# A change to a kernel

A Trainium2 kernel in raw Bass for eight cores. Each change is traced through the code before it is run; then its result is given, and at the end why.

## The inputs

From the reference program:

~~~python
D_MODEL = 1024
BATCH = 4
SEQ = 8192
DEPTH = 1
N_META = 16
ATT_HEAD_DIM = 128
ATT_HEADS = D_MODEL // ATT_HEAD_DIM
ATT_WIDTH = ATT_HEADS * ATT_HEAD_DIM
LRU_WIDTH = D_MODEL
LRU_BLOCK_DIM = 64
LRU_BLOCKS = LRU_WIDTH // LRU_BLOCK_DIM
MIX_WIDTH = ATT_WIDTH + LRU_WIDTH
IN_WIDTH = 4 * ATT_WIDTH + 2 * LRU_WIDTH
CONV_WIDTH = 4
LRU_C = 8.0
Q_BLOCK = 128
RMS_EPS = 1e-6
def setup_inputs(seed: int = 0) -> dict:
    key = jax.random.key(seed)
    ks = jax.random.split(key, 16)
    f32 = jnp.float32
    x = jax.random.normal(ks[0], (BATCH, SEQ, D_MODEL), f32)
    meta_tokens = jax.random.normal(ks[1], (N_META, D_MODEL), f32)
    pre_g = 1.0 + 0.02 * jax.random.normal(ks[2], (DEPTH, D_MODEL), f32)
    post_g = 1.0 + 0.02 * jax.random.normal(ks[3], (DEPTH, D_MODEL), f32)
    w_in = jax.random.normal(ks[4], (DEPTH, D_MODEL, IN_WIDTH), f32) * D_MODEL ** -0.5
    w_out = jax.random.normal(ks[5], (DEPTH, MIX_WIDTH, D_MODEL), f32) * MIX_WIDTH ** -0.5
    att_out_g = 1.0 + 0.02 * jax.random.normal(ks[6], (DEPTH, ATT_WIDTH), f32)
    lru_out_g = 1.0 + 0.02 * jax.random.normal(ks[7], (DEPTH, LRU_WIDTH), f32)
    conv_w = jax.random.normal(ks[8], (DEPTH, CONV_WIDTH, LRU_WIDTH), f32) * CONV_WIDTH ** -0.5
    conv_b = 0.1 * jax.random.normal(ks[9], (DEPTH, LRU_WIDTH), f32)
    gate_a_w = jax.random.normal(ks[10], (DEPTH, LRU_BLOCKS, LRU_BLOCK_DIM, LRU_BLOCK_DIM), f32) * LRU_BLOCK_DIM ** -0.5
    gate_a_b = 0.1 * jax.random.normal(ks[11], (DEPTH, LRU_WIDTH), f32)
    gate_x_w = jax.random.normal(ks[12], (DEPTH, LRU_BLOCKS, LRU_BLOCK_DIM, LRU_BLOCK_DIM), f32) * LRU_BLOCK_DIM ** -0.5
    gate_x_b = 0.1 * jax.random.normal(ks[13], (DEPTH, LRU_WIDTH), f32)
    a_c = jax.random.uniform(ks[14], (DEPTH, LRU_WIDTH), f32, 0.9, 0.999)
    a0 = a_c ** (1.0 / LRU_C)
    lru_lambda = jnp.log(a0) - jnp.log1p(-a0)
    return {"x": x, "meta_tokens": meta_tokens, "pre_g": pre_g, "post_g": post_g,
            "w_in": w_in, "w_out": w_out, "att_out_g": att_out_g, "lru_out_g": lru_out_g,
            "conv_w": conv_w, "conv_b": conv_b, "gate_a_w": gate_a_w, "gate_a_b": gate_a_b,
            "gate_x_w": gate_x_w, "gate_x_b": gate_x_b, "lru_lambda": lru_lambda}
~~~

## The kernel

This version passes the check below. Parts that the changes do not touch are left out, as marked.

~~~python
import numpy as np
import ml_dtypes
from contextlib import ExitStack
import concourse.bass as bass
import concourse.mybir as mybir
from concourse.bass_utils import run_bass_kernel_spmd
F32 = mybir.dt.float32
BF16 = mybir.dt.bfloat16
AF = mybir.ActivationFunctionType
ALU = mybir.AluOpType
D = 1024
NCH = 8
H = 8
N_META = 16
EPS = 1e-6
NV = 88
QSCALE = float(1.0 / np.sqrt(128.0))
def build(SEQ):
    NQ = SEQ // 256
    assert NQ % 8 == 0
    NG = NQ // 4
    NBK = 2 * NQ + 1
    TOK = NBK * 128
    MYT = NQ * 128
    tiles = [(b0, min(4, NBK - b0)) for b0 in range(0, NBK, 4)]
    NT = len(tiles)
    nc = bass.Bass("TRN2", target_bir_lowering=False)
    pe, act, dve, pool, sp = nc.tensor, nc.scalar, nc.vector, nc.gpsimd, nc.sync
    def sem(name):
        return nc.alloc_semaphore(name=name)
    xs_d = nc.dram_tensor("xs", [TOK, D], F32, kind="ExternalInput").ap()
    win_d = nc.dram_tensor("w_in", [D, 6 * D], F32, kind="ExternalInput").ap()
    wout_d = nc.dram_tensor("w_out", [2 * D, D], F32, kind="ExternalInput").ap()
    vecs_d = nc.dram_tensor("vecs", [128, NV], F32, kind="ExternalInput").ap()
    pg_d = nc.dram_tensor("pg_bc", [128, D], F32, kind="ExternalInput").ap()
    gw_d = nc.dram_tensor("gatew", [128, 2, NCH, 128], F32, kind="ExternalInput").ap()
    cbf_d = nc.dram_tensor("cbf", [128, 3, 128], BF16, kind="ExternalInput").ap()
    cf_d = nc.dram_tensor("cf32", [128, 2, 128], F32, kind="ExternalInput").ap()
    km_d = nc.dram_tensor("kmask", [128, 3], F32, kind="ExternalInput").ap()
    tm_d = nc.dram_tensor("tmask", [128, 256], F32, kind="ExternalInput").ap()
    y_d = nc.dram_tensor("y", [MYT, D], F32, kind="ExternalOutput").ap()
    KTs = nc.dram_tensor("KTs", [H, 128, TOK], BF16).ap()
    Vs = nc.dram_tensor("Vs", [H, TOK, 128], BF16).ap()
    As = nc.dram_tensor("As", [H, 128, MYT], BF16).ap()
    Qs = nc.dram_tensor("Qs", [H, 128, MYT], BF16).ap()
    Gs = nc.dram_tensor("Gs", [H, 128, MYT], BF16).ap()
    Ls = nc.dram_tensor("Ls", [NCH, 128, MYT], BF16).ap()
    win_v = win_d.rearrange("(c p) n -> p c n", p=128)
    wout_v = wout_d.rearrange("(c p) n -> p c n", p=128)
    Hq = nc.dram_tensor("Hq", [128, MYT], BF16).ap()
    prg_d = nc.dram_tensor("prg_bc", [128, D], F32, kind="ExternalInput").ap()
    vecs = nc.alloc_sbuf_tensor("vecs_s", [128, NV], F32)
    der = nc.alloc_sbuf_tensor("der_s", [128, 48], F32)
    cbf = nc.alloc_sbuf_tensor("cbf_s", [128, 3, 128], BF16)
    km = nc.alloc_sbuf_tensor("km_s", [128, 3], F32)
    tm = nc.alloc_sbuf_tensor("tm_s", [128, 256], F32)
    cst = nc.alloc_sbuf_tensor("cst_s", [128, 8], F32)
    onesb = nc.alloc_sbuf_tensor("onesb_s", [128, 2], BF16)
    rl = nc.alloc_sbuf_tensor("rl_s", [128, NQ], F32)
    ra = nc.alloc_sbuf_tensor("ra_s", [128, NQ], F32)
    tmp8 = nc.alloc_sbuf_tensor("tmp8_s", [128, 64], F32)
# ... lines 62 to 65 left out
    def agh(h):
        return der[:, 40 + h:41 + h]
    def conv_b(c):
        return vecs[:, 24 + c:25 + c]
    def conv_w(c, j):
        return vecs[:, 56 + c * 4 + j:57 + c * 4 + j]
    def s1(c):
        return der[:, c:c + 1]
    def s2(c):
        return der[:, 8 + c:9 + c]
    def hba(c):
        return der[:, 16 + c:17 + c]
    def hbx(c):
        return der[:, 24 + c:25 + c]
    def lgh(c):
        return der[:, 32 + c:33 + c]
    def my_blocks(b0, nb):
        return [bi for bi in range(nb) if (b0 + bi) % 2 == 0 and (b0 + bi) >= 2]
# ... lines 84 to 87 left out
    def const_sp():
        sp.dma_start(out=vecs[:], in_=vecs_d[:, :]).then_inc(s_ld0, 16)
        sp.dma_start(out=cbf[:], in_=cbf_d[:, :, :]).then_inc(s_ld0, 16)
        sp.dma_start(out=km[:], in_=km_d[:, :]).then_inc(s_ld0, 16)
        sp.dma_start(out=tm[:], in_=tm_d[:, :]).then_inc(s_ld0, 16)
    def const_pool():
        pool.memset(cst[:, 0:1], 1.0).then_inc(s_cst, 1)
        pool.memset(cst[:, 1:2], -0.5).then_inc(s_cst, 1)
        pool.memset(onesb[:], 1.0).then_inc(s_cst, 1)
        pool.wait_ge(s_cst, 3)
    def const_act():
        act.wait_ge(s_ld0, 64)
        act.activation(out=tmp8[:, 0:8], in_=vecs[:, 48:56], func=AF.Exp, scale=-1.0).then_inc(s_tmp8, 1)
        act.wait_ge(s_tmp8, 1)
        act.activation(out=tmp8[:, 8:16], in_=tmp8[:, 0:8], func=AF.Ln, bias=1.0).then_inc(s_tmp8, 1)
    def const_dve():
        dve.wait_ge(s_ld0, 64)
        dve.wait_ge(s_tmp8, 2)
        dve.tensor_scalar(out=der[:, 0:8], in0=tmp8[:, 8:16], scalar1=-4.0, scalar2=None, op0=ALU.mult).then_inc(s_der, 1)
        dve.tensor_scalar(out=der[:, 8:16], in0=tmp8[:, 8:16], scalar1=4.0, scalar2=None, op0=ALU.mult).then_inc(s_der, 1)
        dve.tensor_scalar(out=der[:, 16:32], in0=vecs[:, 32:48], scalar1=0.5, scalar2=None, op0=ALU.mult).then_inc(s_der, 1)
        dve.tensor_scalar(out=der[:, 32:40], in0=vecs[:, 16:24], scalar1=0.5, scalar2=None, op0=ALU.mult).then_inc(s_der, 1)
        dve.tensor_scalar(out=der[:, 40:48], in0=vecs[:, 8:16], scalar1=0.5, scalar2=None, op0=ALU.mult).then_inc(s_der, 1)
    const_sp()
    const_pool()
    const_act()
    const_dve()
    with ExitStack() as es:
        Wb = es.enter_context(nc.sbuf_tensor("Wb", [128, NCH, 6 * D], BF16))
        prg = es.enter_context(nc.sbuf_tensor("prg", [128, D], F32))
        GW = es.enter_context(nc.sbuf_tensor("GW", [128, 2, NCH, 128], BF16))
        Dg = es.enter_context(nc.sbuf_tensor("Dg", [128, NCH, 4, 128], BF16))
        xt = [es.enter_context(nc.sbuf_tensor(f"xt{i}", [128, D], F32)) for i in range(2)]
        ss = es.enter_context(nc.sbuf_tensor("ss", [128, 2, 3], F32))
        ub = [es.enter_context(nc.sbuf_tensor(f"ub{i}", [128, D], BF16)) for i in range(2)]
        uTs = [es.enter_context(nc.sbuf_tensor(f"uT{i}", [128, NCH, 4, 128], BF16)) for i in range(2)]
        kst = [es.enter_context(nc.sbuf_tensor(f"kst{i}", [128, 512], BF16)) for i in range(2)]
        vst = [es.enter_context(nc.sbuf_tensor(f"vst{i}", [128, 4, 128], BF16)) for i in range(2)]
        qst = [es.enter_context(nc.sbuf_tensor(f"qst{i}", [128, 256], BF16)) for i in range(2)]
        gst = [es.enter_context(nc.sbuf_tensor(f"gst{i}", [128, 256], BF16)) for i in range(2)]
        lst = [es.enter_context(nc.sbuf_tensor(f"lst{i}", [128, 256], BF16)) for i in range(2)]
        gt = es.enter_context(nc.sbuf_tensor("gt", [128, 256], F32))
        tgt = es.enter_context(nc.sbuf_tensor("tgt", [128, 256], F32))
        Gsg = es.enter_context(nc.sbuf_tensor("Gsg", [128, 4, 256], F32))
        xlb = es.enter_context(nc.sbuf_tensor("xlb", [128, NCH, 4 + 512], BF16))
        xc = es.enter_context(nc.sbuf_tensor("xc", [128, 512], F32))
        xcb = es.enter_context(nc.sbuf_tensor("xcb", [128, 512], BF16))
        trt = es.enter_context(nc.sbuf_tensor("trt", [128, 512], F32))
        tit = es.enter_context(nc.sbuf_tensor("tit", [128, 512], F32))
        tht = es.enter_context(nc.sbuf_tensor("tht", [128, 512], F32))
        At = es.enter_context(nc.sbuf_tensor("At", [128, 4, 512], F32))
        Vt = es.enter_context(nc.sbuf_tensor("Vt", [128, 4, 512], F32))
        T1 = es.enter_context(nc.sbuf_tensor("T1", [128, 4, 512], F32))
        Hc = [es.enter_context(nc.sbuf_tensor(f"Hc{i}", [128, 512], F32)) for i in range(2)]
        carry = es.enter_context(nc.sbuf_tensor("carry", [128, NCH], F32))
        hs2 = es.enter_context(nc.sbuf_tensor("hs2", [128, 256], F32))
        sqa = [es.enter_context(nc.sbuf_tensor(f"sqa{i}", [128, 256], F32)) for i in range(2)]
        sqs = es.enter_context(nc.sbuf_tensor("sqs", [128, 256], BF16))
        TP = es.enter_context(nc.psum_tensor("TP", [128, NCH, 128], BF16))
        PX = es.enter_context(nc.psum_tensor("PX", [128, 512], F32))
        PK = es.enter_context(nc.psum_tensor("PK", [128, 512], F32))
        PV = es.enter_context(nc.psum_tensor("PV", [128, 512], F32))
        PQ = es.enter_context(nc.psum_tensor("PQ", [128, 512], F32))
        PC = es.enter_context(nc.psum_tensor("PC", [128, 512], F32))
        PR = es.enter_context(nc.psum_tensor("PR", [128, 512], F32))
        PI = es.enter_context(nc.psum_tensor("PI", [128, 512], F32))
# ... lines 154 to 162 left out
        s_ub = sem("ub")
        s_tr = sem("tr")
        s_uT = sem("uT")
        s_px = sem("px")
        s_pq = sem("pq")
        s_pk = sem("pk")
        s_pga = sem("pga")
        s_pc = sem("pc")
        s_pv = sem("pvf")
        s_pgl = sem("pgl")
        s_pr = sem("pr")
        s_pi = sem("pi")
        s_xlb = sem("xlb")
        s_qev = sem("qev")
        s_kev = sem("kev")
        s_vev = sem("vev")
        s_ga = sem("ga")
        s_gmul = sem("gmul")
        s_tail = sem("tail")
        s_xc = sem("xc")
        s_xcb = sem("xcb")
        s_tgl = sem("tgl")
        s_gsg = sem("gsg")
        s_tr2 = sem("tanh_r")
        s_ti2 = sem("tanh_i")
        s_a = sem("a")
        s_th = sem("th")
        s_t1 = sem("t1")
        s_tm = sem("tmask")
        s_v2 = sem("v2")
        s_v3 = sem("v3")
        s_rt = sem("root")
        s_vb = sem("vb")
        s_scan = sem("scan")
        s_carry = sem("carry")
        s_h2 = sem("h2")
        s_hacc = sem("hacc")
        s_sqs = sem("sqs")
        s_lst = sem("lst")
        s_kst = [sem(f"kst{i}") for i in range(2)]
        s_vst = [sem(f"vst{i}") for i in range(2)]
        s_qst = [sem(f"qst{i}") for i in range(2)]
        s_gst = [sem(f"gst{i}") for i in range(2)]
        s_lout = [sem(f"lout{i}") for i in range(2)]
        s_sqo = sem("sqo")
        NS = NT * NCH
        QC, KC, VC, AC, XC, GC = (i * D for i in range(6))
        WORD = [(m, half) for half in range(2) for m in (XC, QC, KC, AC, VC, GC)]
        def weight_group(m, cc):
            return s_wg[WORD.index((m, cc // 4))]
        def tile_of(s):
            ti, cc = divmod(s, NCH)
            b0, nb = tiles[ti]
            mb = my_blocks(b0, nb)
            return ti, cc, b0, nb, mb, len(mb) * 128, (b0 + mb[0] - 2) // 2 * 128
        def v_unit(s):
            ti, cc, b0, nb, mb, QW, q0 = tile_of(s)
            bi, half = cc % 4, cc // 4
            if bi >= nb:
                return None
            return bi, half, 2 * b0 + half * nb + bi
        def next_blocks(s, at):
            ti, cc = divmod(s, NCH)
            if ti + 1 >= NT:
                return []
            return [4 * (ti + 1) + bi for bi in range(tiles[ti + 1][1]) if at[bi] == cc]
        SQ_AT, TR_AT = (0, 1, 3, 5), (1, 2, 4, 6)
        def mine(t, mb, nb):
            if len(mb) == 2:
                return t.rearrange("p (b t) -> p b t", b=4)[:, mb[0]:mb[0] + 3:2, :]
            return t[:, mb[0] * 128:(mb[0] + 1) * 128]
        def packed(t, mb):
            return t.rearrange("p (b t) -> p b t", b=2) if len(mb) == 2 else t
        def front_sp():
            def x_load(n):
                if n >= 2:
                    sp.wait_ge(s_ub, n - 1)
                sp.dma_start(out=xt[n % 2][:], in_=xs_d[n * 128:(n + 1) * 128, :]).then_inc(s_x[n % 2], 16)
            sp.dma_start(out=prg[:], in_=prg_d[:, :]).then_inc(s_prg, 16)
            for n in range(tiles[0][1] + 2):
                x_load(n)
            loaded = tiles[0][1] + 2
            for s in range(NS + 4):
                if s < NS:
                    ti, cc, b0, nb, mb, QW, q0 = tile_of(s)
                    for n in next_blocks(s, SQ_AT):
                        if n + 2 < NBK and n + 2 >= loaded:
                            x_load(n + 2)
                    sp.wait_ge(s_qev, s + 1)
                    sp.dma_start(out=Qs[cc, :, q0:q0 + QW], in_=qst[s % 2][:, :QW]).then_inc(s_qst[s % 2], 16)
                    sp.wait_ge(s_kev, s + 1)
                    sp.dma_start(out=KTs[cc, :, b0 * 128:b0 * 128 + nb * 128],
                                 in_=kst[s % 2][:, :nb * 128]).then_inc(s_kst[s % 2], 16)
                    sp.wait_ge(s_gmul, s + 1)
                    sp.dma_start(out=Gs[cc, :, q0:q0 + QW], in_=gst[s % 2][:, :QW]).then_inc(s_gst[s % 2], 16)
                    unit = v_unit(s)
                    if unit:
                        bi, half, v = unit
                        sp.wait_ge(s_vev, v + 1)
                        sp.dma_start(out=Vs.rearrange("h t d -> t h d")[(b0 + bi) * 128:(b0 + bi + 1) * 128,
                                                                        half * 4:(half + 1) * 4, :],
                                     in_=vst[v % 2][:, :, :]).then_inc(s_vst[v % 2], 16)
                p = s - 4
                if p >= 0:
                    ti, cc, b0, nb, mb, QW, q0 = tile_of(p)
                    sp.wait_ge(s_lst, p + 1)
                    sp.dma_start(out=Ls[cc, :, q0:q0 + QW], in_=lst[p % 2][:, :QW]).then_inc(s_lout[p % 2], 16)
                    if cc == NCH - 1:
                        sp.wait_ge(s_sqs, ti + 1)
                        sp.dma_start(out=Hq[:, q0:q0 + QW], in_=sqs[:, :QW]).then_inc(s_sqo, 16)
        def front_pool():
            for i, (m, half) in enumerate(WORD):
                pool.dma_start(out=Wb[:, :, m + half * 512:m + (half + 1) * 512],
                               in_=win_v[:, :, m + half * 512:m + (half + 1) * 512]).then_inc(s_wg[i], 16)
                if i == 0:
                    pool.dma_start(out=GW[:, :, :, :], in_=gw_d[:, :, :, :]).then_inc(s_gw, 16)
            def norm(n):
                t = ss[:, n % 2, :]
                pool.wait_ge(s_sq, n + 1)
                pool.tensor_scalar(out=t[:, 1:2], in0=t[:, 0:1], scalar1=1.0 / D, scalar2=EPS, op0=ALU.mult,
                                   op1=ALU.add).then_inc(s_ms, 1)
                pool.wait_ge(s_ms, n + 1)
                if n >= 2:
                    pool.wait_ge(s_ub, n - 1)
                pool.tensor_tensor(out=t[:, 2:3], in0=t[:, 1:2], in1=nhalf, op=ALU.pow).then_inc(s_rs, 1)
            for c in range(NCH):
                pool.memset(xlb[:, c, 0:4], 0.0).then_inc(s_zero, 1)
            pool.memset(carry[:, :], 0.0).then_inc(s_zero, 1)
            for n in range(tiles[0][1]):
                norm(n)
            for s in range(NS + 4):
                if s < NS:
                    ti, cc, b0, nb, mb, QW, q0 = tile_of(s)
                    TW = nb * 128
                    for n in next_blocks(s, SQ_AT):
                        norm(n)
                    pool.wait_ge(s_pc, s + 1)
                    pool.tensor_copy(out=xlb[:, cc, 1:4], in_=xlb[:, cc, TW + 1:TW + 4]).then_inc(s_tail, 1)
                p = s - 4
                if p >= 0:
                    ti, cc, b0, nb, mb, QW, q0 = tile_of(p)
                    TW = nb * 128
                    pool.wait_ge(s_scan, p + 1)
                    pool.tensor_copy(out=carry[:, cc:cc + 1], in_=Hc[p % 2][:, TW - 1:TW]).then_inc(s_carry, 1)
                    h = mine(Hc[p % 2][:, :], mb, nb)
                    if cc == 0:
                        if ti >= 2:
                            pool.wait_ge(s_sqs, ti - 1)
                        pool.tensor_tensor(out=packed(sqa[ti % 2][:, :QW], mb), in0=h, in1=h,
                                           op=ALU.mult).then_inc(s_h2, 1)
                    else:
                        pool.wait_ge(s_hacc, (NCH - 1) * ti + cc - 1)
                        pool.tensor_tensor(out=packed(hs2[:, :QW], mb), in0=h, in1=h, op=ALU.mult).then_inc(s_h2, 1)
                        pool.wait_ge(s_h2, p + 1)
                        pool.tensor_tensor(out=sqa[ti % 2][:, :QW], in0=sqa[ti % 2][:, :QW], in1=hs2[:, :QW],
                                           op=ALU.add).then_inc(s_hacc, 1)
                    if cc == NCH - 1:
                        pool.wait_ge(s_hacc, (NCH - 1) * (ti + 1))
                        if ti >= 1:
                            pool.wait_ge(s_sqo, 16 * ti)
                        pool.tensor_copy(out=sqs[:, :QW], in_=sqa[ti % 2][:, :QW]).then_inc(s_sqs, 1)
        def front_pe():
            pe.wait_ge(s_ld0, 64)
            def transposes(n):
                pe.wait_ge(s_ub, n + 1)
                if n >= 1:
                    pe.wait_ge(s_uT, n)
                for c in range(NCH):
                    m = pe.transpose(out=TP[:, c, :], in_=ub[n % 2][:, c * 128:(c + 1) * 128], identity=identb)
                m.then_inc(s_tr, 1)
            for n in range(tiles[0][1]):
                transposes(n)
            for s in range(NS):
                ti, cc, b0, nb, mb, QW, q0 = tile_of(s)
                TW = nb * 128
                uT = uTs[ti % 2]
                def wide(m, out):
                    if ti == 0 and cc % 4 == 0:
                        pe.wait_ge(weight_group(m, cc), 16)
                    for c in range(NCH):
                        rhs = uT[:, c, :nb, :].rearrange("p b t -> p (b t)") if nb == 4 else uT[:, c, 0, :]
                        i = pe.matmul(out[:, :TW], lhsT=Wb[:, c, m + cc * 128:m + (cc + 1) * 128], rhs=rhs,
                                      start=c == 0, stop=c == NCH - 1, skip_group_check=True)
                    return i
                def own(m):
                    if ti == 0 and cc % 4 == 0:
                        pe.wait_ge(weight_group(m, cc), 16)
                    for c in range(NCH):
                        rhs = uT[:, c, mb[0]:mb[0] + 3:2, :] if len(mb) == 2 else uT[:, c, mb[0], :]
                        i = pe.matmul(packed(PQ[:, :QW], mb), lhsT=Wb[:, c, m + cc * 128:m + (cc + 1) * 128], rhs=rhs,
                                      start=c == 0, stop=c == NCH - 1, skip_group_check=True)
                    return i
                if cc == 0:
                    pe.wait_ge(s_uT, b0 + nb)
                if s >= 1:
                    pe.wait_ge(s_xlb, s)
                wide(XC, PX).then_inc(s_px, 1)
                if s >= 1:
                    pe.wait_ge(s_gsg, s)
                own(QC).then_inc(s_pq, 1)
                if s >= 1:
                    pe.wait_ge(s_kev, s)
                wide(KC, PK).then_inc(s_pk, 1)
                pe.wait_ge(s_qev, s + 1)
                own(AC).then_inc(s_pga, 1)
                pe.wait_ge(s_xlb, s + 1)
                if s == 0:
                    pe.wait_ge(s_zero, 9)
                    pe.wait_ge(s_dg, 32)
                    pe.wait_ge(s_gw, 16)
                if s >= 1:
                    pe.wait_ge(s_xcb, s)
                if ti >= 1:
                    pe.wait_ge(s_tail, s - NCH + 1)
                for j in range(4):
                    i = pe.matmul(PC[:, :TW], lhsT=Dg[:, cc, j, :], rhs=xlb[:, cc, 1 + j:1 + j + TW], start=j == 0,
                                  stop=j == 3, skip_group_check=True)
                i.then_inc(s_pc, 1)
                unit = v_unit(s)
                if unit:
                    bi, half, v = unit
                    if ti == 0 and bi == 0:
                        pe.wait_ge(weight_group(VC, cc), 16)
                    if v >= 1:
                        pe.wait_ge(s_vev, v)
                    for c in range(NCH):
                        i = pe.matmul(PV[:, :], lhsT=uT[:, c, bi, :], rhs=Wb[:, c, VC + half * 512:VC + (half + 1) * 512],
                                      start=c == 0, stop=c == NCH - 1, skip_group_check=True)
                    i.then_inc(s_pv, 1)
                pe.wait_ge(s_gmul, s + 1)
                own(GC).then_inc(s_pgl, 1)
                for n in next_blocks(s, TR_AT):
                    transposes(n)
                pe.wait_ge(s_xcb, s + 1)
                if s >= 1:
                    pe.wait_ge(s_tr2, s)
                    pe.wait_ge(s_ti2, s)
                pe.matmul(PR[:, :TW], lhsT=GW[:, 0, cc, :], rhs=xcb[:, :TW], start=True, stop=True,
                          skip_group_check=True).then_inc(s_pr, 1)
                pe.matmul(PI[:, :TW], lhsT=GW[:, 1, cc, :], rhs=xcb[:, :TW], start=True, stop=True,
                          skip_group_check=True).then_inc(s_pi, 1)
        def front_act():
            def squares(n):
                act.wait_ge(s_x[n % 2], 16 * (n // 2 + 1))
                if n >= 2:
                    act.wait_ge(s_tr, n - 1)
                    act.wait_ge(s_rs, n - 1)
                act.activation(out=ub[n % 2][:], in_=xt[n % 2][:], func=AF.Square,
                               accum_out=ss[:, n % 2, 0:1]).then_inc(s_sq, 1)
            def evict(n):
                ti, bi = n // 4, n % 4
                act.wait_ge(s_tr, n + 1)
                if ti >= 2 and bi == 0:
                    act.wait_ge(s_pgl, NCH * (ti - 1))
                act.activation(out=uTs[ti % 2][:, :, bi, :], in_=TP[:, :, :], func=AF.Identity).then_inc(s_uT, 1)
            def roots(b):
                TW = tile_of(4 * b)[3] * 128
                act.wait_ge(s_v3, 4 * (b + 1))
                act.activation(out=Vt[:, :, :TW], in_=Vt[:, :, :TW], func=AF.Sqrt, scale=0.25).then_inc(s_rt, 1)
            for n in range(tiles[0][1]):
                squares(n)
# ... lines 424 to 426 left out
            for s in range(NS + 1):
                if s == NS:
                    roots(NS // 4 - 1)
                    break
                ti, cc, b0, nb, mb, QW, q0 = tile_of(s)
                TW = nb * 128
                act.wait_ge(s_px, s + 1)
                if ti >= 1:
                    act.wait_ge(s_tail, s - NCH + 1)
                act.activation(out=xlb[:, cc, 4:4 + TW], in_=PX[:, :TW], func=AF.Identity).then_inc(s_xlb, 1)
                act.wait_ge(s_pq, s + 1)
                if s >= 2:
                    act.wait_ge(s_qst[s % 2], 16 * (s // 2))
                act.activation(out=qst[s % 2][:, :QW], in_=PQ[:, :QW], func=AF.Identity, scale=QSCALE).then_inc(s_qev, 1)
                act.wait_ge(s_pk, s + 1)
                if s >= 2:
                    act.wait_ge(s_kst[s % 2], 16 * (s // 2))
                act.activation(out=kst[s % 2][:, :TW], in_=PK[:, :TW], func=AF.Identity).then_inc(s_kev, 1)
                if s % 4 == 0 and s >= 4:
                    roots(s // 4 - 1)
                act.wait_ge(s_pga, s + 1)
                if s >= 1:
                    act.wait_ge(s_gmul, s)
                act.activation(out=gt[:, :QW], in_=PQ[:, :QW], func=AF.Tanh, scale=0.5).then_inc(s_ga, 1)
                for n in next_blocks(s, SQ_AT):
                    squares(n)
                act.wait_ge(s_pgl, s + 1)
                if s >= 1:
                    act.wait_ge(s_gsg, s)
                act.activation(out=tgt[:, :QW], in_=PQ[:, :QW], func=AF.Tanh, scale=0.5).then_inc(s_tgl, 1)
                for n in next_blocks(s, TR_AT):
                    evict(n)
                act.wait_ge(s_pr, s + 1)
                if s >= 1:
                    act.wait_ge(s_th, s)
                act.activation(out=trt[:, :TW], in_=PR[:, :TW], func=AF.Tanh, scale=0.5, bias=hba(cc)).then_inc(s_tr2, 1)
                act.wait_ge(s_pi, s + 1)
                if s >= 1:
                    act.wait_ge(s_t1, s)
                act.activation(out=tit[:, :TW], in_=PI[:, :TW], func=AF.Tanh, scale=0.5, bias=hbx(cc)).then_inc(s_ti2, 1)
                act.wait_ge(s_tr2, s + 1)
                if s >= 4:
                    act.wait_ge(s_scan, s - 3)
                act.activation(out=At[:, s % 4, :TW], in_=trt[:, :TW], func=AF.Exp, scale=s1(cc),
                               bias=s1(cc)).then_inc(s_a, 1)
                if s >= 1:
                    act.wait_ge(s_v3, s)
                act.activation(out=tht[:, :TW], in_=trt[:, :TW], func=AF.Tanh, scale=s2(cc), bias=s2(cc)).then_inc(s_th, 1)
        def front_dve():
            def scaled(n):
                dve.wait_ge(s_rs, n + 1)
                dve.scalar_tensor_tensor(out=ub[n % 2][:], in0=xt[n % 2][:], scalar=ss[:, n % 2, 2:3], in1=prg[:, :],
                                         op0=ALU.mult, op1=ALU.mult).then_inc(s_ub, 1)
# ... lines 480 to 487 left out
            for s in range(NS + 4):
                r = s - 1
                if 0 <= r < NS:
                    ti, cc, b0, nb, mb, QW, q0 = tile_of(r)
                    TW = nb * 128
                    dve.wait_ge(s_ti2, r + 1)
                    dve.wait_ge(s_xc, r + 1)
                    if r >= 4:
                        dve.wait_ge(s_vb, r - 3)
                    dve.scalar_tensor_tensor(out=T1[:, r % 4, :TW], in0=tit[:, :TW], scalar=1.0, in1=xc[:, :TW],
                                             op0=ALU.add, op1=ALU.mult).then_inc(s_t1, 1)
                    dve.wait_ge(s_a, r + 1)
                    if r >= 4:
                        dve.wait_ge(s_scan, r - 3)
                    dve.tensor_tensor(out=Vt[:, r % 4, :TW], in0=At[:, r % 4, :TW], in1=At[:, r % 4, :TW],
                                      op=ALU.mult).then_inc(s_v2, 1)
                    if ti == 0:
                        dve.wait_ge(s_t1, r + 1)
                        dve.tensor_tensor(out=T1[:, r % 4, 0:256], in0=T1[:, r % 4, 0:256], in1=tm[:, :],
                                          op=ALU.mult).then_inc(s_tm, 1)
                    dve.wait_ge(s_v2, r + 1)
                    dve.wait_ge(s_th, r + 1)
                    dve.scalar_tensor_tensor(out=Vt[:, r % 4, :TW], in0=Vt[:, r % 4, :TW], scalar=1.0, in1=tht[:, :TW],
                                             op0=ALU.add, op1=ALU.mult).then_inc(s_v3, 1)
                if s < NS:
                    ti, cc, b0, nb, mb, QW, q0 = tile_of(s)
                    TW = nb * 128
                    dve.wait_ge(s_ga, s + 1)
                    if s >= 2:
                        dve.wait_ge(s_gst[s % 2], 16 * (s // 2))
                    dve.scalar_tensor_tensor(out=gst[s % 2][:, :QW], in0=gt[:, :QW], scalar=1.0, in1=PQ[:, :QW],
                                             op0=ALU.add, op1=ALU.mult).then_inc(s_gmul, 1)
                    dve.wait_ge(s_pc, s + 1)
                    if s >= 1:
                        dve.wait_ge(s_pi, s)
                    dve.tensor_scalar(out=xcb[:, :TW], in0=PC[:, :TW], scalar1=conv_b(cc), scalar2=None,
                                      op0=ALU.add).then_inc(s_xcb, 1)
                    if s >= 1:
                        dve.wait_ge(s_t1, s)
                    dve.tensor_scalar(out=xc[:, :TW], in0=PC[:, :TW], scalar1=conv_b(cc), scalar2=None,
                                      op0=ALU.add).then_inc(s_xc, 1)
                p = s - 4
                if p >= 0:
                    tip, cp, b0p, nbp, mbp, QWp, q0p = tile_of(p)
                    TWp = nbp * 128
                    dve.wait_ge(s_rt, p // 4 + 1)
                    dve.wait_ge(s_t1, p + 1)
                    if tip == 0:
                        dve.wait_ge(s_tm, p + 1)
                    dve.tensor_tensor(out=Vt[:, p % 4, :TWp], in0=T1[:, p % 4, :TWp], in1=Vt[:, p % 4, :TWp],
                                      op=ALU.mult).then_inc(s_vb, 1)
                if s < NS:
                    unit = v_unit(s)
# ... lines 541 to 545 left out
                        dve.tensor_copy(out=vst[v % 2][:, :, :],
                                        in_=PV[:, :].rearrange("p (h d) -> p h d", h=4)).then_inc(s_vev, 1)
                if p >= 0:
                    dve.wait_ge(s_vb, p + 1)
                    if tip >= 1:
                        dve.wait_ge(s_carry, p - NCH + 1)
                    else:
                        dve.wait_ge(s_zero, 9)
                    if p >= 2:
                        dve.wait_ge(s_h2, p - 1)
                        dve.wait_ge(s_lst, p - 1)
                    dve.tensor_tensor_scan(out=Hc[p % 2][:, :TWp], data0=At[:, p % 4, :TWp], data1=Vt[:, p % 4, :TWp],
                                           initial=carry[:, cp:cp + 1], op0=ALU.mult, op1=ALU.add).then_inc(s_scan, 1)
                if s < NS:
                    for n in next_blocks(s, SQ_AT):
                        scaled(n)
                if p >= 0:
                    dve.wait_ge(s_scan, p + 1)
                    dve.wait_ge(s_gsg, p + 1)
                    if p >= 2:
                        dve.wait_ge(s_lout[p % 2], 16 * (p // 2))
                    dve.scalar_tensor_tensor(out=packed(lst[p % 2][:, :QWp], mbp), in0=mine(Hc[p % 2][:, :], mbp, nbp),
                                             scalar=lgh(cp), in1=packed(Gsg[:, p % 4, :QWp], mbp), op0=ALU.mult,
                                             op1=ALU.mult).then_inc(s_lst, 1)
                if s < NS:
                    dve.wait_ge(s_tgl, s + 1)
                    if s >= 4:
                        dve.wait_ge(s_lst, s - 3)
                    dve.scalar_tensor_tensor(out=Gsg[:, s % 4, :QW], in0=tgt[:, :QW], scalar=1.0, in1=PQ[:, :QW],
                                             op0=ALU.add, op1=ALU.mult).then_inc(s_gsg, 1)
        front_sp()
        front_pool()
        front_pe()
        front_act()
        front_dve()
        NV2 = 2 * NBK
        for eng in (sp, pe, act, dve, pool):
            for i in range(2):
                eng.wait_ge(s_kst[i], 16 * (NS // 2))
                eng.wait_ge(s_qst[i], 16 * (NS // 2))
                eng.wait_ge(s_gst[i], 16 * (NS // 2))
                eng.wait_ge(s_lout[i], 16 * (NS // 2))
                eng.wait_ge(s_vst[i], 16 * (NV2 // 2))
            eng.wait_ge(s_sqo, 16 * NT)
            eng.wait_ge(s_pi, NS)
            eng.wait_ge(s_th, NS)
    with ExitStack() as es_outer:
        acc = es_outer.enter_context(nc.sbuf_tensor("acc", [128, MYT], F32))
        s_attg = sem("attg")
        s_acc = sem("acc")
        s_as = [[sem(f"as{a}{b}") for b in range(2)] for a in range(2)]
        with ExitStack() as es:
            KT = [es.enter_context(nc.sbuf_tensor(f"KT{i}", [128, TOK], BF16)) for i in range(2)]
            Vh = [es.enter_context(nc.sbuf_tensor(f"Vh{i}", [128, NBK, 128], BF16)) for i in range(2)]
            Qg = [[es.enter_context(nc.sbuf_tensor(f"Qg{a}{b}", [128, 512], BF16)) for b in range(2)] for a in range(2)]
            Gg = [[es.enter_context(nc.sbuf_tensor(f"Gg{a}{b}", [128, 512], BF16)) for b in range(2)] for a in range(2)]
            ast = [[es.enter_context(nc.sbuf_tensor(f"ast{a}{b}", [128, 512], BF16)) for b in range(2)] for a in range(2)]
            NE, NGB, NL, NR, NW = 6, 5, 3, 3, 3
            E = [es.enter_context(nc.sbuf_tensor(f"E{i}", [128, 2, 512], F32)) for i in range(NE)]
            Gb = [es.enter_context(nc.sbuf_tensor(f"Gb{i}", [128, 512], F32)) for i in range(NGB)]
            Lb = [es.enter_context(nc.sbuf_tensor(f"Lb{i}", [128, 2, 512], BF16)) for i in range(NL)]
            R = [es.enter_context(nc.sbuf_tensor(f"R{i}", [128, 512], F32)) for i in range(NR)]
            Wt = [es.enter_context(nc.sbuf_tensor(f"Wt{i}", [128, 2, 512], BF16)) for i in range(NW)]
            sqf = [es.enter_context(nc.sbuf_tensor(f"sqf{i}", [128, 512], F32)) for i in range(2)]
            Z = [es.enter_context(nc.psum_tensor(f"Z{i}", [128, 2, 512], F32)) for i in range(2)]
            C = [es.enter_context(nc.psum_tensor(f"C{i}", [128, 512], F32)) for i in range(2)]
            O = [es.enter_context(nc.psum_tensor(f"O{i}", [128, 512], F32)) for i in range(2)]
            cf = es.enter_context(nc.sbuf_tensor("cf_s", [128, 2, 128], F32))
# ... lines 614 to 657 left out
                def heads(h):
                    s = h % 2
                    sp.dma_start(out=KT[s][:], in_=KTs[h, :, :]).then_inc(s_kT[s], 16)
                    sp.dma_start(out=Vh[s][:, 0, :], in_=Vs[h, 0:128, :]).then_inc(s_vh[s], 16)
                    sp.dma_start(out=Vh[s][:, 1:, :].rearrange("p (s two) d -> p s (two d)", two=2),
                                 in_=Vs[h, 128:, :].rearrange("(s i two) d -> i s (two d)", i=128,
                                                              two=2)).then_inc(s_vh[s], 16)
                def queries(st, gn):
                    it = start_of[(st, gn)]
                    q0 = it["j0"] * 128
                    sp.dma_start(out=Qg[st][gn % 2][:], in_=Qs[it["h"], :, q0:q0 + 512]).then_inc(s_qg[st][gn % 2], 16)
                    sp.dma_start(out=Gg[st][gn % 2][:], in_=Gs[it["h"], :, q0:q0 + 512]).then_inc(s_gg[st][gn % 2], 16)
# ... lines 670 to 685 left out
            def att_pool():
                def square_sum(i):
                    it = its[i]
                    e, q0 = nend[i], it["j0"] * 128
                    pool.wait_ge(s_sq, e + 1)
                    if it["h"] == 0:
                        pool.tensor_copy(out=acc[:, q0:q0 + 512], in_=sqf[e % 2][:, :]).then_inc(s_acc, 1)
                    else:
                        pool.wait_ge(s_acc, e)
                        pool.tensor_tensor(out=acc[:, q0:q0 + 512], in0=acc[:, q0:q0 + 512], in1=sqf[e % 2][:, :],
                                           op=ALU.add).then_inc(s_acc, 1)
                for i in ends:
                    square_sum(i)
# ... lines 699 to 718 left out
                def suffix(i):
                    it = its[i]
                    c0, st = it["col0"], it["st"]
                    pe.wait_ge(s_l, i + 1)
                    if i >= 2:
                        pe.wait_ge(s_r, i - 1)
                    m = pe.matmul(C[st][:, c0:512], lhsT=trineg, rhs=Lb[i % NL][:, 0, c0:512], start=it["first"],
                                  stop=it["last"], skip_group_check=True)
                    if not it["last"]:
                        m = pe.matmul(C[st][:, c0:512], lhsT=trineg, rhs=Lb[i % NL][:, 1, c0:512], start=False, stop=False,
                                      skip_group_check=True)
                    m.then_inc(s_tri, 1)
                def rest(i):
                    it = its[i]
                    c0, st = it["col0"], it["st"]
                    if it["last"]:
                        return
                    pe.wait_ge(s_r, i + 1)
                    for par in range(2):
                        m = pe.matmul(C[st][:, c0:512], lhsT=restneg, rhs=Lb[i % NL][:, par, c0:512], start=False, stop=False,
                                      skip_group_check=True)
                    m.then_inc(s_rest, 1)
# ... lines 741 to 767 left out
            def att_act():
                def expz(i):
                    it = its[i]
                    c0 = it["col0"]
                    act.wait_ge(s_z, i + 1)
                    if i >= NE:
                        act.wait_ge(s_w, i - NE + 1)
                    if it["last"]:
                        act.activation(out=E[i % NE][:, 0, :], in_=Z[i % 2][:, 0, :], func=AF.Exp).then_inc(s_e, 1)
                    else:
                        act.activation(out=E[i % NE][:, :, c0:512], in_=Z[i % 2][:, :, c0:512],
                                       func=AF.Exp).then_inc(s_e, 1)
                def logs(i):
                    it = its[i]
# ... lines 782 to 788 left out
                    if it["last"]:
                        act.activation(out=Lb[i % NL][:, 0, :], in_=E[i % NE][:, 0, :], func=AF.Ln, bias=1.0,
                                       scale=km[:, 0:1]).then_inc(s_l, 1)
                    elif it["sb"] == 0:
                        act.activation(out=Lb[i % NL][:, :, c0:512], in_=E[i % NE][:, :, c0:512], func=AF.Ln, bias=1.0,
                                       scale=km[:, 1:2]).then_inc(s_l, 1)
                    else:
                        act.activation(out=Lb[i % NL][:, :, c0:512], in_=E[i % NE][:, :, c0:512], func=AF.Ln,
                                       bias=1.0).then_inc(s_l, 1)
                def decay(i):
                    it = its[i]
                    c0 = it["col0"]
                    act.wait_ge(s_tri, i + 1)
                    if i >= NR:
                        act.wait_ge(s_w, i - NR + 1)
                    act.activation(out=R[i % NR][:, c0:512], in_=C[it["st"]][:, c0:512], func=AF.Exp).then_inc(s_r, 1)
                def square(i):
                    it = its[i]
                    if not it["last"]:
                        return
                    e = nend[i]
                    act.wait_ge(s_pv, i + 1)
                    if e >= 2:
                        act.wait_ge(s_acc, e - 1)
                    act.activation(out=sqf[e % 2][:, :], in_=O[it["st"]][:, :], func=AF.Square).then_inc(s_sq, 1)
                for k in range(-4, n + 3):
                    if 0 <= k + 4 < n:
# ... lines 816 to 822 left out
            def att_dve():
                def mask(i):
                    it = its[i]
                    c0 = it["col0"]
                    if it["diag"]:
                        dve.wait_ge(s_e, i + 1)
                        dve.tensor_tensor(out=E[i % NE][:, :, c0:c0 + 128], in0=E[i % NE][:, :, c0:c0 + 128],
                                          in1=cf[:, :, :], op=ALU.mult).then_inc(s_em, 1)
                def second(i):
# ... lines 832 to 841 left out
                    dve.scalar_tensor_tensor(out=Gb[pi % NGB][:, c0:512], in0=E[i % NE][:, 0, c0:512], scalar=1.0,
                                             in1=E[i % NE][:, 1, c0:512], op0=ALU.add, op1=ALU.mult).then_inc(s_g, 1)
                def weight0(i):
                    it = its[i]
                    c0 = it["col0"]
                    dve.wait_ge(s_r, i + 1)
                    if i >= NW:
                        dve.wait_ge(s_pv, i - NW + 1)
                    if it["last"]:
                        dve.tensor_tensor(out=Wt[i % NW][:, 0, :], in0=E[i % NE][:, 0, :], in1=R[i % NR][:, :],
                                          op=ALU.mult).then_inc(s_w, 1)
                    else:
                        dve.tensor_tensor(out=Wt[i % NW][:, 0, c0:512], in0=E[i % NE][:, 0, c0:512],
                                          in1=R[i % NR][:, c0:512], op=ALU.mult)
                def weight1(i):
                    it = its[i]
                    if it["last"]:
                        return
                    c0, pi = it["col0"], npair[i]
                    dve.wait_ge(s_g, pi + 1)
                    dve.tensor_tensor(out=Wt[i % NW][:, 1, c0:512], in0=Gb[pi % NGB][:, c0:512], in1=R[i % NR][:, c0:512],
                                      op=ALU.mult).then_inc(s_w, 1)
                def group_end(i):
                    it = its[i]
                    if not it["last"]:
                        return
                    e, st, gn = nend[i], it["st"], it["gn"]
                    dve.wait_ge(s_sq, e + 1)
                    dve.wait_ge(s_gg[st][gn % 2], 16 * (gn // 2 + 1))
                    if gn >= 2:
                        dve.wait_ge(s_as[st][gn % 2], 16 * (gn // 2))
                    dve.scalar_tensor_tensor(out=ast[st][gn % 2][:, :], in0=O[st][:, :], scalar=agh(it["h"]),
                                             in1=Gg[st][gn % 2][:, :], op0=ALU.mult, op1=ALU.mult).then_inc(s_attg, 1)
# ... lines 875 to 897 left out
        with ExitStack() as es:
            Wo = es.enter_context(nc.sbuf_tensor("Wo", [128, 16, D], BF16))
            stage = [es.enter_context(nc.sbuf_tensor(f"stgO{i}", [128, 16, 512], F32)) for i in range(2)]
            la = [es.enter_context(nc.sbuf_tensor(f"la{i}", [128, H, 128], BF16)) for i in range(2)]
            lb = [es.enter_context(nc.sbuf_tensor(f"lb{i}", [128, NCH, 128], BF16)) for i in range(2)]
            accb = es.enter_context(nc.sbuf_tensor("accb", [128, MYT], BF16))
            hqb = es.enter_context(nc.sbuf_tensor("hqb", [128, MYT], BF16))
            pg = es.enter_context(nc.sbuf_tensor("pg_s", [128, D], F32))
# ... lines 906 to 909 left out
            xr = [es.enter_context(nc.sbuf_tensor(f"xr{i}", [128, D], F32)) for i in range(2)]
            yt = [es.enter_context(nc.sbuf_tensor(f"yt{i}", [128, D], F32)) for i in range(2)]
            ot = [es.enter_context(nc.sbuf_tensor(f"ot{i}", [128, D], F32)) for i in range(2)]
            junk = [es.enter_context(nc.sbuf_tensor(f"junkO{i}", [128, D], BF16)) for i in range(2)]
            ssy = es.enter_context(nc.sbuf_tensor("ssy", [128, 8], F32))
            YA = [[es.enter_context(nc.psum_tensor(f"YA{i}{hh}", [128, 512], F32)) for hh in range(2)] for i in range(2)]
            YL = [[es.enter_context(nc.psum_tensor(f"YL{i}{hh}", [128, 512], F32)) for hh in range(2)] for i in range(2)]
# ... lines 917 to 941 left out
                def load(j):
                    s = j % 2
                    if j >= 2:
                        sp.wait_ge(s_yl, 2 * (j - 1))
                        sp.wait_ge(s_ot, j - 1)
                    sp.dma_start(out=la[s][:, :, :],
                                 in_=As.rearrange("c p t -> p c t")[:, :, j * 128:(j + 1) * 128]).then_inc(s_la[s], 16)
                    sp.dma_start(out=lb[s][:, :, :],
                                 in_=Ls.rearrange("c p t -> p c t")[:, :, j * 128:(j + 1) * 128]).then_inc(s_lb[s], 16)
                    sp.dma_start(out=xr[s][:], in_=xs_d[(2 * j + 2) * 128:(2 * j + 3) * 128, :]).then_inc(s_xr[s], 16)
# ... lines 952 to 994 left out
            def out_act():
                act.wait_ge(s_stgO[1], 16)
                for c in range(16):
                    act.activation(out=Wo[:, c, 512:1024], in_=stage[1][:, c, :], func=AF.Identity).then_inc(s_coA, 1)
                for j in range(NQ):
                    s = j % 2
                    act.wait_ge(s_y2, 2 * (j + 1))
                    if j >= 2:
                        act.wait_ge(s_ry, j - 1)
                        act.wait_ge(s_sy, j - 1)
                    act.activation(out=junk[s][:], in_=yt[s][:], func=AF.Square,
                                   accum_out=ssy[:, s * 4:s * 4 + 1]).then_inc(s_sy, 1)
            def out_pool():
# ... lines 1008 to 1011 left out
                for j in range(NQ):
# ... lines 1013 to 1016 left out
                    pool.tensor_scalar(out=ssy[:, s * 4 + 1:s * 4 + 2], in0=ssy[:, s * 4:s * 4 + 1], scalar1=1.0 / D,
                                       scalar2=EPS, op0=ALU.mult, op1=ALU.add).then_inc(s_my, 1)
                    pool.wait_ge(s_my, j + 1)
                    pool.tensor_tensor(out=ssy[:, s * 4 + 2:s * 4 + 3], in0=ssy[:, s * 4 + 1:s * 4 + 2], in1=nhalf,
                                       op=ALU.pow).then_inc(s_ry, 1)
                    pool.wait_ge(s_on, j + 1)
                    pool.wait_ge(s_xr[s], 16 * (j // 2 + 1))
                    pool.tensor_tensor(out=ot[s][:], in0=ot[s][:], in1=xr[s][:], op=ALU.add).then_inc(s_ot, 1)
            def out_dve():
                dve.tensor_copy(out=accb[:, :], in_=acc[:, :]).then_inc(s_accb, 1)
                dve.wait_ge(s_ssa, 1)
                dve.tensor_scalar(out=ra[:, :], in0=YL[1][1][:, 0:NQ], scalar1=1.0 / D, scalar2=EPS, op0=ALU.mult,
                                  op1=ALU.add).then_inc(s_msa, 1)
                dve.wait_ge(s_ssl, 1)
                dve.tensor_scalar(out=rl[:, :], in0=YL[1][0][:, 0:NQ], scalar1=1.0 / D, scalar2=EPS, op0=ALU.mult,
                                  op1=ALU.add).then_inc(s_msa, 1)
                dve.wait_ge(s_stgO[0], 16)
                for c in range(16):
                    dve.tensor_copy(out=Wo[:, c, 0:512], in_=stage[0][:, c, :]).then_inc(s_coD, 1)
                for j in range(NQ):
# ... lines 1037 to 1043 left out
                    for hh in range(2):
# ... lines 1045 to 1050 left out
                        dve.scalar_tensor_tensor(out=yt[s][:, hh * 512:(hh + 1) * 512], in0=YL[s][hh][:, :],
                                                 scalar=rl[:, j:j + 1], in1=yt[s][:, hh * 512:(hh + 1) * 512],
                                                 op0=ALU.mult, op1=ALU.add).then_inc(s_y2, 1)
                    dve.wait_ge(s_ry, j + 1)
                    if j >= 2:
# ... lines 1056 to 1064 left out
def host_inputs(x, meta_tokens, pre_g, post_g, w_in, w_out, att_out_g, lru_out_g, conv_w, conv_b,
                gate_a_w, gate_a_b, gate_x_w, gate_x_b, lru_lambda):
    B, SEQ, _ = x.shape
    NQ = SEQ // 256
    NBK = 2 * NQ + 1
    TOK = NBK * 128
    f32 = np.float32
    bf = ml_dtypes.bfloat16
    def pc(v):
        return np.ascontiguousarray(np.asarray(v, f32).reshape(8, 128).T)
# ... lines 1075 to 1102 left out
    for core in range(2 * B):
# ... lines 1104 to 1119 left out
_CACHE = {}
def kernel(**inputs):
    x = np.asarray(inputs["x"])
    B, SEQ, _ = x.shape
    NQ = SEQ // 256
# ... lines 1125 to 1130 left out
    for core in range(2 * B):
# ... lines 1132 to 1137 left out
~~~

## The check

Each version is built for the chip and then run in the instruction-level simulator with its race detector on. The run must end, and the outputs must be finite and agree with the reference within bounds. A version can fail by a data race, a semaphore race, a deadlock, NaN or inf, wrong values, a read of memory that it has not written, or a refusal by the build. The simulator fills memory that was never written with NaN and refuses most reads of bytes that still belong to an earlier tile.

## Change 1, to the kernel above

~~~diff
--- before.py
+++ after.py
@@ -126,9 +126,10 @@
         qst = [es.enter_context(nc.sbuf_tensor(f"qst{i}", [128, 256], BF16)) for i in range(2)]
         gst = [es.enter_context(nc.sbuf_tensor(f"gst{i}", [128, 256], BF16)) for i in range(2)]
         lst = [es.enter_context(nc.sbuf_tensor(f"lst{i}", [128, 256], BF16)) for i in range(2)]
+        gar = es.enter_context(nc.sbuf_tensor("gar", [128, 256], F32))
         gt = es.enter_context(nc.sbuf_tensor("gt", [128, 256], F32))
         tgt = es.enter_context(nc.sbuf_tensor("tgt", [128, 256], F32))
-        Gsg = es.enter_context(nc.sbuf_tensor("Gsg", [128, 4, 256], F32))
+        Gsg = es.enter_context(nc.sbuf_tensor("Gsg", [128, 5, 256], F32))
         xlb = es.enter_context(nc.sbuf_tensor("xlb", [128, NCH, 4 + 512], BF16))
         xc = es.enter_context(nc.sbuf_tensor("xc", [128, 512], F32))
         xcb = es.enter_context(nc.sbuf_tensor("xcb", [128, 512], BF16))
@@ -182,6 +183,8 @@
         s_xc = sem("xc")
         s_xcb = sem("xcb")
         s_tgl = sem("tgl")
+        s_gar = sem("gar")
+        s_glr = sem("glr")
         s_gsg = sem("gsg")
         s_tr2 = sem("tanh_r")
         s_ti2 = sem("tanh_i")
@@ -358,7 +361,8 @@
                     pe.wait_ge(s_xlb, s)
                 wide(XC, PX).then_inc(s_px, 1)
                 if s >= 1:
-                    pe.wait_ge(s_gsg, s)
+                    pe.wait_ge(s_tgl, s)
+                    pe.wait_ge(s_glr, s)
                 own(QC).then_inc(s_pq, 1)
                 if s >= 1:
                     pe.wait_ge(s_kev, s)
@@ -371,7 +375,7 @@
                     pe.wait_ge(s_dg, 32)
                     pe.wait_ge(s_gw, 16)
                 if s >= 1:
-                    pe.wait_ge(s_xcb, s)
+                    pe.wait_ge(s_xc, s)
                 if ti >= 1:
                     pe.wait_ge(s_tail, s - NCH + 1)
                 for j in range(4):
@@ -389,7 +393,8 @@
                         i = pe.matmul(PV[:, :], lhsT=uT[:, c, bi, :], rhs=Wb[:, c, VC + half * 512:VC + (half + 1) * 512],
                                       start=c == 0, stop=c == NCH - 1, skip_group_check=True)
                     i.then_inc(s_pv, 1)
-                pe.wait_ge(s_gmul, s + 1)
+                pe.wait_ge(s_ga, s + 1)
+                pe.wait_ge(s_gar, s + 1)
                 own(GC).then_inc(s_pgl, 1)
                 for n in next_blocks(s, TR_AT):
                     transposes(n)
@@ -448,12 +453,16 @@
                 if s >= 1:
                     act.wait_ge(s_gmul, s)
                 act.activation(out=gt[:, :QW], in_=PQ[:, :QW], func=AF.Tanh, scale=0.5).then_inc(s_ga, 1)
+                act.activation(out=gar[:, :QW], in_=PQ[:, :QW], func=AF.Identity).then_inc(s_gar, 1)
                 for n in next_blocks(s, SQ_AT):
                     squares(n)
                 act.wait_ge(s_pgl, s + 1)
                 if s >= 1:
                     act.wait_ge(s_gsg, s)
                 act.activation(out=tgt[:, :QW], in_=PQ[:, :QW], func=AF.Tanh, scale=0.5).then_inc(s_tgl, 1)
+                if s >= 5:
+                    act.wait_ge(s_lst, s - 4)
+                act.activation(out=Gsg[:, s % 5, :QW], in_=PQ[:, :QW], func=AF.Identity).then_inc(s_glr, 1)
                 for n in next_blocks(s, TR_AT):
                     evict(n)
                 act.wait_ge(s_pr, s + 1)
@@ -512,10 +521,10 @@
                 if s < NS:
                     ti, cc, b0, nb, mb, QW, q0 = tile_of(s)
                     TW = nb * 128
-                    dve.wait_ge(s_ga, s + 1)
+                    dve.wait_ge(s_gar, s + 1)
                     if s >= 2:
                         dve.wait_ge(s_gst[s % 2], 16 * (s // 2))
-                    dve.scalar_tensor_tensor(out=gst[s % 2][:, :QW], in0=gt[:, :QW], scalar=1.0, in1=PQ[:, :QW],
+                    dve.scalar_tensor_tensor(out=gst[s % 2][:, :QW], in0=gt[:, :QW], scalar=1.0, in1=gar[:, :QW],
                                              op0=ALU.add, op1=ALU.mult).then_inc(s_gmul, 1)
                     dve.wait_ge(s_pc, s + 1)
                     if s >= 1:
@@ -565,14 +574,12 @@
                     if p >= 2:
                         dve.wait_ge(s_lout[p % 2], 16 * (p // 2))
                     dve.scalar_tensor_tensor(out=packed(lst[p % 2][:, :QWp], mbp), in0=mine(Hc[p % 2][:, :], mbp, nbp),
-                                             scalar=lgh(cp), in1=packed(Gsg[:, p % 4, :QWp], mbp), op0=ALU.mult,
+                                             scalar=lgh(cp), in1=packed(Gsg[:, p % 5, :QWp], mbp), op0=ALU.mult,
                                              op1=ALU.mult).then_inc(s_lst, 1)
                 if s < NS:
-                    dve.wait_ge(s_tgl, s + 1)
-                    if s >= 4:
-                        dve.wait_ge(s_lst, s - 3)
-                    dve.scalar_tensor_tensor(out=Gsg[:, s % 4, :QW], in0=tgt[:, :QW], scalar=1.0, in1=PQ[:, :QW],
-                                             op0=ALU.add, op1=ALU.mult).then_inc(s_gsg, 1)
+                    dve.wait_ge(s_glr, s + 1)
+                    dve.scalar_tensor_tensor(out=Gsg[:, s % 5, :QW], in0=tgt[:, :QW], scalar=1.0,
+                                             in1=Gsg[:, s % 5, :QW], op0=ALU.add, op1=ALU.mult).then_inc(s_gsg, 1)
         front_sp()
         front_pool()
         front_pe()
~~~

### Trace

**Step 1. The hunks in order.**
- Allocations: new `gar` [128, 256] F32; `Gsg` goes from 4 to 5 slots.
- Semaphores: new `s_gar` and `s_glr`.
- PE before `own(QC)`: `s_gsg >= s` becomes `s_tgl >= s` and `s_glr >= s` (bank PQ).
- PE before the PC matmuls: `s_xcb >= s` becomes `s_xc >= s`.
- PE before `own(GC)`: `s_gmul >= s+1` becomes `s_ga >= s+1` and `s_gar >= s+1`.
- ACT: an Identity copy PQ to `gar`, incrementing `s_gar`. After the `tgt` tanh, an Identity copy PQ to `Gsg[:, s % 5]` behind `s_lst >= s - 4` when s >= 5, incrementing `s_glr`.
- DVE gate multiply: waits `s_gar`, reads `gar` in place of PQ.
- DVE `lst`: slot `p % 5`.
- DVE Gsg: waits `s_glr`, multiplies in place; the waits on `s_tgl` and `s_lst >= s-3` are gone.

**Step 2. Does SBUF still hold it?** Bytes per partition at SEQ 8192 (NQ = 32).
- Persistent: 352+192+768+12+1024+32+4+128+128+256 = 2896.
- Weights and front buffers: Wb 98304, prg 4096, GW 4096, Dg 8192, xt 8192, ss 24, ub 4096, uT 16384, for 143384.
- Staging kst, vst, qst, gst, lst: 7168, for 150552.
- gt and tgt 2048, old Gsg 4096, xlb 8256, xc 2048, xcb 1024, for 168024.
- trt, tit, tht 6144; At, Vt, T1 24576; Hc 4096; carry 32; hs2 1024; sqa 2048; sqs 512, for 206456.

With the persistent part the old total is 209352. The change adds 1024 + 1024, giving 211400. The Trainium skill's SBUF page gives about 208 KiB usable, so about 1,400 bytes remain. Rounding up `km`, `onesb` and `ss` costs a few dozen bytes. Lines 62 to 65 and 154 to 162 are left out. Names used but not printed there (`identb`, `trineg`, `restneg`, `nhalf`; `s_x`, `s_wg`, `s_prg` and others) account for such lines without buffers, though this cannot be confirmed. On the printed lines it fits, narrowly.

**Step 3. Bank PQ: can a PE write meet a reader?** The readers are now all on ACT, four or five per trip.
- s = 0: QC is written; ACT evicts to `qst` (`s_qev` = 1). PE waits `s_qev >= 1`, then AC. ACT reads for `gt` (`s_ga` = 1) and `gar` (`s_gar` = 1). PE waits both at 1, then GC (`s_pgl` = 1). ACT reads for `tgt` (`s_tgl` = 1) and `Gsg` slot 0 (`s_glr` = 1).
- s = 1: PE waits `s_tgl >= 1` and `s_glr >= 1` before QC.

DVE no longer touches PQ, so the removed waits on `s_gsg` and `s_gmul` have no PQ read left to protect. Middle and last trips repeat with s shifted. Ordered.

**Step 4. Did those PE waits order anything else?** Each PE destination is checked without them.
- PX: `s_xlb >= s`. PK: `s_kev >= s`. PV: `s_vev >= v`. PR and PI: `s_tr2 >= s`, `s_ti2 >= s`. TP: `s_uT >= n`.
- PC has two DVE readers, `xcb` first and `xc` second. The old `s_xcb >= s` covered only the first, and the second was covered through the later `s_gsg`. With `s_gsg` gone, a matmul could have collided with the `xc` read; the new `pe.wait_ge(s_xc, s)` names the later reader. VectorE's queue is strict FIFO according to the PSUM page, and `xcb` is issued before `xc`, so both are done.

PE's input `xcb` is rewritten only after `dve.wait_ge(s_pi, s)`. `uTs` is rewritten after `s_pgl` of the earlier tile, and GC is the last uT reader of its trip. Nothing is left uncovered.

**Step 5. `gar` and `gt`: who writes before the read, who overwrites?** ACT writes `gt`, then `gar`; DVE waits `s_gar >= s+1` alone. Is `gt` finished then? ScalarE is a strict FIFO engine by the skill's PSUM page, and `gt`'s write precedes `gar`'s on it. The kernel already leans on this kind of order: `weight0` carries no increment in the normal case and `s_w` on `weight1` stands for both. For the overwrite at trip s, `act.wait_ge(s_gmul, s)` sits ahead of both ACT instructions, and gate multiply s-1 reads both buffers. `QW` is the same on both sides: 128 at tile 0 (mb = [2]), 256 in the middle, 128 at the last tile (b0 = 64).

**Step 6. Gsg's five slots.**
- s = 0..4 write slots 0..4 with no wait; each slot is fresh.
- s = 5 writes slot 0 after `s_lst >= 1`, meaning `lst` of p = 0, slot 0's reader, is complete.
- s = 9 writes slot 4 after `s_lst >= 5`, so p = 4 is done.
- Last, s = NS-1: needs `s_lst >= NS-5`, the p = NS-6 reader of the same slot.

Could ACT write a slot that DVE is reading at the same time? In DVE trip s, `lst` reads slot (s-4) % 5 = (s+1) % 5. ACT's write to that slot is for trip s+1 and needs `s_lst >= s-3`, which is this very `lst`. This is why five slots are needed: with four, the raw copy of trip s would land on slot (s-4) % 4 before its reader. The DVE write of trip s-5 is also past, because `lst` waits `s_gsg >= p+1`.

**Step 7. The in-place multiply.** Out and `in1` are the same pattern `Gsg[:, s % 5, :QW]`, F32, step 1. The DVE page's overlap hazard concerns partial overlap and two-port modes, whereas this is a two-input operation over identical elements; the code already does this with `Vt`. `dve.wait_ge(s_glr, s + 1)` orders the raw copy, and the `tgt` tanh precedes it on ACT. `tgt`'s next write waits `s_gsg >= s`. `lst` then waits `s_gsg >= p+1`. All inputs start at partition 0. The dropped `s_lst >= s-3` on DVE guarded a slot now guarded on ACT.

**Step 8. A cycle?** ACT at s waits `s_gsg >= s` and then `s_lst >= s-4`. The second is `lst` of p = s-5, issued in DVE trip s-1 before that trip's Gsg multiply, so the first wait already implies it. DVE trip s-1 needs `s_glr >= s`, from ACT's previous trip. `roots` at s = 4 waits `s_v3 >= 4`, produced at the head of DVE trip 4, which needs DVE trip 3 finished, and so only `s_glr` = 4. PE's `s_xc >= s` comes from DVE trip s-1, whose `s_t1` needs only earlier work. No circle appears.

**Step 9. Semaphores and phase end.** `s_gar` and `s_glr` are each incremented by one ACT instruction per trip, so every wait value has a single meaning. At the end `s_th >= NS` follows the last PQ reads on ACT, and `s_gst` and `s_lout` cover `gar` and `Gsg`. front_act and front_dve are partly left out; the missing lines are not in the changed regions.

**Step 10. Values.** The PQ copies are fp32 to fp32 through Identity with no scale, and the products keep their formulas.

**Step 11. Weighing.** No fault was found. The riskiest new access is ACT's raw write into `Gsg[:, s % 5]` while `lst` may lag, closed by `act.wait_ge(s_lst, s - 4)`. The PC bank comes next, closed by `pe.wait_ge(s_xc, s)`. The remaining doubt is the about 1,400 bytes of SBUF slack. The forecast is a pass.

Verdict before the run: it passes the check (chance of passing: 88 in 100).

### Result

The version passed the check. It also gave the right result on a Trainium2 chip.

## Why change 1 passed

A near version failed with a data race:

~~~text
PsumBankConflict: PSUM bank conflict (core 0): PE WRITE(PC) and the earlier DVE READ(PC) both use PSUM bank 5, partitions 0-31, and nothing orders them: the earlier instruction is DVE instruction #44 and engine PE is only synchronized with DVE instructions through #43.
Prior Instruction I-17314 : DVE TensorScalarPtr out=[dt.float32@xc_set:[[512, 128], [1, 512]]] in=[dt.float32@PC_set:[[512, 128], [1, 512]], dt.float32@vecs_s_set+24:[[88, 128], [1, 1]]] op0=AluOpType.add reverse0=False op1=AluOpType.bypass reverse1=False apply_transpose=False is_tensor_scalar_addr=False is_scalar_tensor_tensor=False is_tensor_tensor_scan=False negate_second_output=False  update:S[xc]++1
[cut]
~~~

From that version to this one:

~~~diff
--- before.py
+++ after.py
@@ -376,5 +376,5 @@
                     pe.wait_ge(s_gw, 16)
                 if s >= 1:
-                    pe.wait_ge(s_xcb, s)
+                    pe.wait_ge(s_xc, s)
                 if ti >= 1:
                     pe.wait_ge(s_tail, s - NCH + 1)
~~~

The change takes DVE off bank PQ: `gar` and the raw copy in `Gsg[:, s % 5, :QW]` now feed its multiplies, so PE's waits on `s_gmul` and `s_gsg` go. The old `s_gsg >= s` did a second job. On DVE, trip s-1 issues `xcb`, then `xc`, both reading PC, and later the Gsg multiply. PE's wait on `s_gsg` therefore covered the `xc` read, while `s_xcb` covered only the read before it.

The near version keeps `pe.wait_ge(s_xcb, s)`. Its message names PE's write of PC against the DVE read that increments `xc`, instruction #44, with PE synchronized only through #43, which fits the `xcb` instruction. In the first trips (s < 5), where the race was reported, PE's other waits on DVE ahead of that matmul reach no later: `s_xlb`, `s_tgl`, `s_glr`, `s_kev` and `s_qev` come from ACT, and the ACT waits behind them reach DVE no further than `s_v3 >= s - 1`, at the head of DVE trip s-1, which precedes `xcb`. PE's direct waits on `s_ub` and `s_vev` reach at most DVE trip s-2, and its `s_xcb` wait ahead of PR in trip s-1 names `xcb` itself.

This version waits `pe.wait_ge(s_xc, s)`, the increment of the last PC reader. The deciding rule is in the message and the PSUM page: two engines on one bank and quadrant need an order. The other new risk, the five-slot `Gsg`, is closed by `act.wait_ge(s_lst, s - 4)`.

The trace in hindsight. The forecast was right. Step 4 decided it: it found that `s_gsg` had covered the second PC reader and that `s_xc` replaces it, which the near run confirms. Step 5, "`weight0` carries no increment in the normal case and `s_w` on `weight1` stands for both": true, but that is DVE precedent, not ACT; the order of `gt` before `gar` rests on the FIFO sentence of the PSUM page. Recounted: 209352 old, 211400 new, about 1,400 left, slots s % 5 against p = s-5, all agree. Step 2 rested partly on left-out lines 62 to 65 and 154 to 162; the pass settles that space doubt. Step 9 says the left-out lines lie outside the changed regions, which the hunks bear out. Two sentences are loose. Step 3 says "four or five per trip": ACT reads PQ exactly five times in every trip, for `qst`, `gt`, `gar`, `tgt` and `Gsg`. Step 6 says five slots are needed: that holds for the wait `s_lst >= s - 4`, while four slots behind `s_lst >= s - 3` on ACT would also keep each raw copy after its slot's reader. Neither touches the verdict.

To carry over. When a change removes a wait because its named reader moved to another engine, list every earlier instruction on the signalling engine that the wait also covered, and for each shared PSUM bank check that a remaining wait covers the last reader, not only the first.
